# A transformer encoder layer with two feed-forwards, retention and sparse attention

A Trainium2 kernel in Tile, and a series of changes to it. Each change is traced through the code, then its result is given.

The kernel runs a gated feed-forward, a block of projections that feeds retention heads and masked attention, an output projection and a second feed-forward, with a residual and a layer norm after each part. In the projections, matmul operands are split into a high and a low float32r part, and each product is the sum of three matmuls in PSUM; scalar and vector instructions empty the banks and, with gpsimd ones, prepare the next operands. Large tiles share the 34 slots of tag "u", most weights pass through "wr" and "wh", and scratch tiles use "s" and "t". Side work such as conditioning, indexing, top-k, retention, attention and the spill of the residual to DRAM is written as generators that `tick()` resumes between groups of matmuls. Loads are chained in code order, as are the matmuls and transposes, and Tile derives the remaining waits from the accesses to each tile.

## The inputs

The reference program's inputs, by name, type and shape:

~~~text
x_prompt: float32 [1, 512, 1024]
x_sample: float32 [1, 32, 1024]
c_prompt: float32 [1, 1024]
c_sample: float32 [1, 1024]
cache_k: float32 [1, 1, 512, 8, 64]
cache_v: float32 [1, 1, 512, 8, 64]
cache_idx_k: float32 [1, 1, 512, 64]
state_ret: float32 [1, 1, 4, 128, 128]
w_cond: float32 [1, 1024, 9216]
b_cond: float32 [1, 9216]
ffn1_w_gate: float32 [1, 1024, 2816]
ffn1_w_up: float32 [1, 1024, 2816]
ffn1_w_down: float32 [1, 2816, 1024]
ln1_g: float32 [1, 1024]
ln1_b: float32 [1, 1024]
w_in: float32 [1, 1024, 4168]
w_out: float32 [1, 1024, 1024]
ln2_g: float32 [1, 1024]
ln2_b: float32 [1, 1024]
ffn2_w_gate: float32 [1, 1024, 2816]
ffn2_w_up: float32 [1, 1024, 2816]
ffn2_w_down: float32 [1, 2816, 1024]
ln3_g: float32 [1, 1024]
ln3_b: float32 [1, 1024]
~~~

## The kernel

This version passes the check below. Parts that the changes do not touch are left out, as marked.

~~~python
import math
from contextlib import ExitStack
import numpy as np
import concourse.bass as bass
import concourse.tile as tile
from concourse import mybir
from concourse._compat import with_exitstack
F32 = mybir.dt.float32
FR = mybir.dt.float32r
I32 = mybir.dt.int32
AF = mybir.ActivationFunctionType
ALU = mybir.AluOpType
NOSYNC = mybir.DependencyInfo(mybir.DependencyClass.NoSync, mybir.DependencyReason.DATA)
P = 128
D = 1024
ND = D // P
TP = 512
TS = 32
T = TP + TS
HT = T // 2
FF = 2816
NF = FF // P
ALPHA = 2.0 ** 0.25
EPS = 1e-5
NEG = -1e30
MARK = -3.4e38
GAM = [1.0 - 2.0 ** (-5.0 - h) for h in range(4)]
HALVES = ((0, HT), (HT, T))
SEGS = ((((0, HT), 0),), (((HT, TP), 0), ((TP, T), 1)))
DOWN_G = ((0, 8), (8, 15), (15, 22))
AHEAD = 2
@with_exitstack
def encoder_layer_kernel(ctx, tc, xT, cT, wc1, w_cond, b_condT, lnp, w_gu1, w_dn1, w_in, w_out, w_gu2, w_dn2,
                         ckT, cv, cikT, s0, cmat, ropes, dec, csm,
                         yT, akT, avT, ikT, st_p, st_s):
    nc = tc.nc
    ctx.enter_context(nc.allow_low_precision("operands are split exactly into two float32r parts"))
    const = ctx.enter_context(tc.tile_pool(name="const", bufs=1))
    up = ctx.enter_context(tc.tile_pool(name="up", bufs=34))
    wr = ctx.enter_context(tc.tile_pool(name="wr", bufs=3))
    wh = ctx.enter_context(tc.tile_pool(name="wh", bufs=4))
    sp = ctx.enter_context(tc.tile_pool(name="sp", bufs=4))
    sm = ctx.enter_context(tc.tile_pool(name="sm", bufs=4))
    pp = ctx.enter_context(tc.tile_pool(name="pp", bufs=4, space=bass.MemoryType.PSUM))
    def unit(name, dt=F32):
        return up.tile([P, 2, T], dt, name=name, tag="u")
    def scr(name, shape=None, dt=F32):
        return sp.tile(shape or [P, T], dt, name=name, tag="s", bufs=3)
    def half_scr(name, shape=None):
        return sp.tile(shape or [P, HT], F32, name=name, tag="t", bufs=4)
    def bank(tag, name):
        return pp.tile([P, 512], F32, name=name, tag=tag, bufs=dict(a=3, l=2, t=2, o=1)[tag])
    last = {}
    def ordered(kind, r):
        if kind in last:
            tc.add_manual_dep(r.ins, last[kind], NOSYNC, reason="order of issue")
        last[kind] = r.ins.name
    def load(*a):
        ordered("load", nc.sync.dma_start(*a))
    def mm(*a, **kw):
        ordered("pe", nc.tensor.matmul(*a, **kw))
    def turned(*a):
        ordered("pe", nc.tensor.transpose(*a))
# ... lines 64 to 66 left out
    def resume(job, base):
        n = next(job, None)
        if n is not None:
            jobs.append((base + n, job))
    def spawn(job):
        resume(job, now[0] + 1)
    def tick():
        now[0] += 1
        due = [j for t, j in jobs if t <= now[0]]
        jobs[:] = [x for x in jobs if x[0] > now[0]]
        for job in due:
            resume(job, now[0])
    c_sb = const.tile([P, ND, 2], F32, name="c_sb")
    load(c_sb, cT)
    cm = const.tile([P, 2 * P + 32], F32, name="cm")
    load(cm, cmat)
    ident, ones, e0 = cm[:, 0:P], cm[:, P:2 * P], cm[:, 2 * P:]
    bc = const.tile([P, 72], F32, name="bc")
    load(bc, b_condT)
    modT = const.tile([P, 2, 72], F32, name="modT")
    lp = const.tile([P, 6, ND], F32, name="lp")
    load(lp, lnp)
    cz = const.tile([P, ND, 32], F32, name="cz")
    nc.vector.memset(cz, 0.0)
    ct = const.tile([P, ND, 2], F32, name="ct")
    nc.scalar.activation(ct, c_sb, AF.Tanh, scale=0.5)
    nc.vector.tensor_scalar(ct, ct, 0.5, 0.5, op0=ALU.mult, op1=ALU.add)
    nc.vector.tensor_mul(cz[:, :, 0:2], ct, c_sb)
    def mod(r, m):
        return modT[:, r, 8 * m:8 * m + 8]
    def fetch_w(src, n, name):
        raw = wr.tile([P, ND, P], F32, name=f"wr_{name}", tag="wr")
        load(raw[:, :n, :], src)
        return raw
    def split_w(raw, n, name, lo_eng=None, pool=None, pin=False):
        if pool is None:
            hl = wh.tile([P, 2, ND, P], FR, name=f"wh_{name}", tag="wh")
            hi, lo = hl[:, 0], hl[:, 1]
        else:
            hi, lo = (pool.tile([P, ND, P], FR, name=f"wu_{name}", tag="u") for _ in range(2))
        c = nc.scalar.copy(hi[:, :n, :], raw[:, :n, :])
        if pin:
            tc.keep_in_program_order(c)
        (lo_eng or nc.gpsimd).tensor_tensor(lo[:, :n, :], raw[:, :n, :], hi[:, :n, :].bitcast(F32), op=ALU.subtract)
        return hi, lo
    def mm3(ps, hl, k, act, a, b, start, stop):
        hi, lo = hl
        mm(ps, hi[:, k, :], act[:, 0, a:b], start=start, stop=False)
        mm(ps, hi[:, k, :], act[:, 1, a:b], start=False, stop=False)
        mm(ps, lo[:, k, :], act[:, 0, a:b], start=False, stop=stop)
    stream = []
    split = []
    def ensure(n):
        while len(split) < n and stream:
            src, cnt, kw = stream.pop(0)
            split.append(split_w(fetch_w(src, cnt, "w"), cnt, "w", **kw))
    def next_w():
        ensure(1 + AHEAD)
        return split.pop(0)
    def queue_w(src, n=ND, **kw):
        stream.append((src, n, kw))
    def new_h(name):
        return [unit(f"{name}{d}", FR) for d in range(ND)]
    def k_outer(accs, act, i, step=2):
        a, b = HALVES[i]
        for k in range(ND):
            for hl, ps in accs:
                mm3(ps, hl, k, act[k], a, b, k == 0, k == ND - 1)
            if k % step == step - 1:
                tick()
    def ffn_mm(st, h, which, i):
        hls, banks = st
        if hls[which] is None:
            hls[which] = next_w()
        a, b = HALVES[i]
        ps = bank("a" if which == 0 else "lt"[i], f"gu{which}_{i}")[:, :HT]
        for k in range(ND):
            mm3(ps, hls[which], k, h[k], a, b, k == 0, k == ND - 1)
        banks[which, i] = ps
        tick()
    def ffn_act(st, hid, i):
        a, b = HALVES[i]
        pg, pu = st[1][0, i], st[1][1, i]
        t = half_scr("tnh")
        nc.scalar.activation(t, pg, AF.Tanh, scale=0.5)
        nc.vector.scalar_tensor_tensor(t, t, 1.0, pg, op0=ALU.add, op1=ALU.mult)
        nc.vector.tensor_tensor(t, t, pu, op=ALU.mult)
        nc.scalar.copy(hid[:, 0, a:b], t)
        nc.vector.tensor_tensor(hid[:, 1, a:b], t, hid[:, 0, a:b].bitcast(F32), op=ALU.subtract)
    def ffn_up(h, hid):
        st = [None, None], {}
        for which in range(2):
            for i in range(2):
                ffn_mm(st, h, which, i)
        for i in range(2):
            ffn_act(st, hid, i)
    def xv(xr, d):
        return xr[d // 2][:, d % 2, :]
    def proj_residual(act, xr, coef, order, finish, need=()):
        last = order[-1][2] - 1
        hls, banks, left = {}, {}, {}
        Q = scr("Q", [P, 2, HT])
        S = scr("S", [P, 2, HT])
        def shift(i):
# ... lines 171 to 174 left out
            pr = sp.tile([P, HT], FR, name="shr", tag="t", bufs=4)
# ... lines 176 to 182 left out
            for j in range(4):
                nc.vector.tensor_tensor(xr[j][:, :, a:b], xr[j][:, :, a:b], cb, op=ALU.subtract)
            for j in range(2):
                for e in range(2):
                    xe = xr[j][:, e, a:b]
                    if j + e == 0:
                        nc.scalar.activation(Q[:, i], xe, AF.Square)
                    else:
                        t = half_scr("sq")
                        nc.scalar.activation(t, xe, AF.Square)
# ... lines 193 to 200 left out
        def gather(d, i):
            a, b = HALVES[i]
            x = xv(xr, d)
            t = half_scr("sq")
            nc.scalar.activation(t, x[:, a:b], AF.Square)
            nc.vector.tensor_add(S[:, i], S[:, i], x[:, a:b])
            nc.vector.tensor_add(Q[:, i], Q[:, i], t)
        for d, k0, k1, i in order:
# ... lines 209 to 224 left out
            for (sa, sb), r in SEGS[i]:
                nc.vector.scalar_tensor_tensor(x[:, sa:sb], ps[:, sa - a:sb - a], coef[r][:, d:d + 1], x[:, sa:sb],
                                               op0=ALU.mult, op1=ALU.add)
            if d == 3:
                spawn(shift(i))
            if d > 3:
                if waiting[i] is None:
                    gather(d, i)
                else:
                    waiting[i].append(d)
            if d == 7:
                spawn(finish(i, S, Q))
            tick()
    def ln_half(xr, S, Q, i):
        a, b = HALVES[i]
        pm = bank("t", "pm")
        mm(pm[:, :HT], ones, S[:, i], start=True, stop=True)
        pv = bank("t", "pv")
        mm(pv[:, :HT], ones, Q[:, i], start=True, stop=True)
        v, z = half_scr("lnv"), half_scr("lnz")
        y = sp.tile([P, HT], F32, name="lny", tag="rs", bufs=2)
        nc.scalar.activation(z, pm[:, :HT], AF.Square)
        nc.vector.scalar_tensor_tensor(v, pv[:, :HT], EPS, z, op0=ALU.add, op1=ALU.subtract)
        rsqrt(v, y, z)
        m = half_scr("lnm")
        nc.scalar.copy(m, pm[:, :HT])
        mean = m.unsqueeze(1).to_broadcast([P, 2, HT])
        for j in range(4):
            nc.gpsimd.tensor_tensor(xr[j][:, :, a:b], xr[j][:, :, a:b], mean, op=ALU.subtract)
        return y
    def rsqrt(v, y, z):
        yi = y.bitcast(I32)
        nc.vector.tensor_scalar(yi, v.bitcast(I32), 1, None, op0=ALU.logical_shift_right)
        nc.vector.tensor_scalar(yi, yi, -1, 0x5F3759DF, op0=ALU.mult, op1=ALU.add)
        for _ in range(3):
            nc.vector.scalar_tensor_tensor(z, y, -0.5, y, op0=ALU.mult, op1=ALU.mult)
            nc.vector.tensor_tensor(z, z, v, op=ALU.mult)
            nc.vector.scalar_tensor_tensor(y, z, 1.5, y, op0=ALU.add, op1=ALU.mult)
    def ln_to_h(xr, G, B, name):
        hn = []
        rs = [None, None]
        def finish(i, S, Q):
            yield 1
            rs[i] = ln_half(xr, S, Q, i)
            if i == 0:
                yield 3
                ensure(4)
                hn.extend(new_h(name))
            a0 = HALVES[i][0]
            for d in range(ND):
                x, h = xv(xr, d), hn[d]
                t = half_scr("ht")
                for (a, b), r in SEGS[i]:
                    u = t[:, a - a0:b - a0]
                    nc.vector.scalar_tensor_tensor(u, x[:, a:b], G[r][:, d:d + 1], rs[i][:, a - a0:b - a0],
                                                   op0=ALU.mult, op1=ALU.mult)
                    nc.scalar.activation(h[:, 0, a:b], u, AF.Identity, bias=B[r][:, d:d + 1])
                    nc.vector.scalar_tensor_tensor(h[:, 1, a:b], u, B[r][:, d:d + 1], h[:, 0, a:b].bitcast(F32),
                                                   op0=ALU.add, op1=ALU.subtract)
        return hn, rs, finish
    def residual_next(xr, rs, al, j):
        for i, (a, b) in enumerate(HALVES):
            rb = rs[i].unsqueeze(1).to_broadcast([P, 2, HT])
            tc.keep_in_program_order(nc.gpsimd.tensor_tensor(xr[j][:, :, a:b], xr[j][:, :, a:b], rb, op=ALU.mult))
        for d in (2 * j, 2 * j + 1):
            tc.keep_in_program_order(nc.scalar.activation(xv(xr, d), xv(xr, d), AF.Identity, bias=al[1][:, d:d + 1],
                                                          scale=al[0][:, d:d + 1]))
    def small(name):
        return const.tile([P, ND], F32, name=name)
    def mod_consts(n, msh, msc, lg, lb):
        G, B = [], []
        for r in range(2):
            g, bb = small(f"G{n}{r}"), small(f"B{n}{r}")
            nc.vector.tensor_scalar(g, mod(r, msc), 1.0, None, op0=ALU.add)
            nc.vector.tensor_mul(bb, g, lb)
            nc.vector.tensor_add(bb, bb, mod(r, msh))
            nc.vector.tensor_mul(g, g, lg)
            G.append(g)
            B.append(bb)
        return G, B
    def gate_coef(n, m, c):
        out = []
        for r in range(2):
            g = small(f"C{n}{r}")
            nc.vector.tensor_scalar(g, mod(r, m), c, c, op0=ALU.mult, op1=ALU.add)
            out.append(g)
        return out
    def alpha_ln(n, lg, lb):
        ag, ab = small(f"ag{n}"), small(f"ab{n}")
        nc.vector.tensor_scalar(ag, lg, ALPHA, None, op0=ALU.mult)
        nc.vector.tensor_scalar(ab, lb, ALPHA, None, op0=ALU.mult)
        return ag, ab
    DN = [(d, *g, i) for d in range(6) for g in DOWN_G for i in range(2)]
    DN += [(6, 0, 8, 0), (6, 0, 8, 1), (6, 8, 15, 0), (6, 8, 15, 1), (6, 15, 22, 0)]
    DN += [(7, *g, 0) for g in DOWN_G] + [(6, 15, 22, 1)] + [(7, *g, 1) for g in DOWN_G]
    OUT = [(d, 0, 8, i) for i in range(2) for d in range(ND)]
    def queue_ffn(w_gu, w_dn, f0):
        for f in range(f0, NF):
            for which in range(2):
                queue_w(w_gu[f, which])
        for d in range(ND):
            for k0, k1 in DOWN_G:
                queue_w(w_dn[d][:, k0:k1, :], k1 - k0)
# ... lines 328 to 338 left out
    g1 = const.tile([P, 2, ND], F32, name="g1")
    sts = [([None, None], {}) for _ in range(2)]
    ACC = ((0, 0, 0, "a"), (0, 0, 1, "a"), (0, 1, 0, "a"), (0, 1, 1, "o"), (1, 0, 0, "t"), (1, 0, 1, "t"))
    done = [0] * len(ACC)
    def catch_up(n, top):
        f, which, i, tag = ACC[n]
        hls, banks = sts[f]
        a, b = HALVES[i]
        if top > done[n] and done[n] == 0:
            banks[which, i] = bank(tag, "gu_e")[:, :HT]
        while done[n] < top:
            k = done[n]
            mm3(banks[which, i], hls[which], k, h[k], a, b, k == 0, k == ND - 1)
            done[n] += 1
    wcs, raws = [], []
    for d in range(ND):
        for q in range(2):
            wcs.append(up.tile([P, 4, 256], F32, name="wc1", tag="u"))
# ... lines 357 to 361 left out
    for d in range(ND):
# ... lines 363 to 371 left out
        if d in (0, 1, 2, 7):
            n = min(d, 3)
            sts[n // 2][0][n % 2] = split_w(raws[n], ND, "gu_e", nc.vector if n in (1, 2) else None,
                                             up if n < 2 else None, True)
        me = half_scr("me", [P, P])
        nc.scalar.copy(me, pc[:, 0:P])
# ... lines 378 to 387 left out
        for i in range(2):
            for (a, b), r in SEGS[i]:
                sc, sh = g1[:, r, d:d + 1], modT[:, r, d:d + 1]
                nc.scalar.activation(h[d][:, 0, a:b], x[:, a:b], AF.Identity, bias=sh, scale=sc)
                f = half_scr("hf")[:, :b - a]
                nc.vector.tensor_scalar(f, x[:, a:b], sc, sh, op0=ALU.mult, op1=ALU.add)
                nc.vector.tensor_tensor(h[d][:, 1, a:b], f, h[d][:, 0, a:b].bitcast(F32), op=ALU.subtract)
        for n in range(2):
            catch_up(n, d)
    for top in (ND - 1, ND):
        for n in range(len(ACC)):
            catch_up(n, top)
    ensure(AHEAD)
    onesr = const.tile([P, P], FR, name="onesr")
    nc.vector.tensor_scalar(onesr, ones, 2.0, None, op0=ALU.mult)
    def cond_done(m, acc):
        yield 3
        pc = bank("o", "cc")
        for j in range(2):
            for r in range(2):
                g = 2 * j + r
                mm(pc[32 * g:32 * g + 32, :], e0, acc[r][:, 512 * j:512 * j + 512], start=True,
                   stop=True, tile_position=(0, 32 * g), skip_group_check=True)
        me = scr("mec", [P, 512])
        nc.scalar.copy(me, pc)
        yield 1
        pt = bank("t", "cct")
        for t in range(4):
            turned(pt[:, t * P:(t + 1) * P], me[:, t * P:(t + 1) * P], ident)
        v = pt.rearrange("p (t j r z) -> p r j t z", t=4, j=2, z=32)[:, :, :, :, 0]
        for r in range(2):
            nc.vector.tensor_tensor(modT[:, r, 8 * m:8 * m + 8].rearrange("p (j t) -> p j t", t=4), v[:, r],
                                    bc[:, 8 * m:8 * m + 8].rearrange("p (j t) -> p j t", t=4), op=ALU.add)
    def cond():
        for m in range(2, 9):
            acc = [up.tile([P, 1024], F32, name=f"ca{m}_{r}", tag="u") for r in range(2)]
            for d in range(ND):
                w = up.tile([P, 1024], F32, name=f"wc{m}_{d}", tag="u")
                load(w, w_cond[d * P:(d + 1) * P, 1024 * m:1024 * m + 1024])
                for r in range(2):
                    c = cz[:, d, r:r + 1]
                    if d == 0:
                        nc.vector.tensor_scalar(acc[r], w, c, None, op0=ALU.mult)
                    else:
                        nc.vector.scalar_tensor_tensor(acc[r], w, c, acc[r], op0=ALU.mult, op1=ALU.add)
                yield 1
            spawn(cond_done(m, acc))
    hid = []
    for f in range(NF):
        hid.append(unit("hid", FR))
        if f < 2:
            if f == 1:
                for i in range(2):
                    ffn_mm(sts[1], h, 1, i)
            for i in range(2):
                ffn_act(sts[f], hid[f], i)
        else:
            ffn_up(h, hid[f])
        if f == 1:
            for j in range(4):
                nc.gpsimd.tensor_scalar(xr[j], xr[j], ALPHA, 0.0, op0=ALU.mult, op1=ALU.add)
            spawn(cond())
    C1 = gate_coef(1, 2, 0.25)
    al1 = alpha_ln(1, lp[:, 0, :], lp[:, 1, :])
    al2 = alpha_ln(2, lp[:, 2, :], lp[:, 3, :])
    G2, B2 = mod_consts(2, 3, 4, lp[:, 0, :], lp[:, 1, :])
    h, rs, fin = ln_to_h(xr, G2, B2, "h2_")
    proj_residual(hid, xr, C1, DN, fin)
    C2 = gate_coef(2, 5, 1.0)
    C3 = gate_coef(3, 8, 0.25)
    G3, B3 = mod_consts(3, 6, 7, lp[:, 2, :], lp[:, 3, :])
    xd = nc.dram_tensor("x_spill", [4, P, 2 * T], F32, kind="Internal").ap()
    def project(evac):
        hl = next_w()
        for i, (a, b) in enumerate(HALVES):
            ps = bank("a", "in")[:, :HT]
            for k in range(ND):
                mm3(ps, hl, k, h[k], a, b, k == 0, k == ND - 1)
            evac(ps, a, b)
            tick()
    SWAP = list(range(32))
    for q_ in range(8):
        SWAP[q_], SWAP[q_ + 8] = q_ + 8, q_
    def taken(name):
        zs = unit(name)
        def evac(ps, a, b):
            nc.scalar.copy(zs[:, 0, a:b], ps)
        return zs, evac
    def rope_partial(zs, out):
        z, sw = zs[:, 0, :], zs[:, 1, :]
        nc.vector.stream_shuffle(sw, z, SWAP)
        nc.gpsimd.tensor_mul(sw, sw, tabA[:, 1, :])
        nc.vector.tensor_mul(out, z, tabA[:, 0, :])
        nc.vector.tensor_add(out, out, sw)
    def project_partial(out):
        zs, evac = taken("zs")
        project(evac)
        rope_partial(zs, out)
    def project_full(out):
        sw = scr("sw")
        def evac(ps, a, b):
            nc.scalar.copy(sw[0:64, a:b], ps[64:128])
            nc.scalar.copy(sw[64:128, a:b], ps[0:64])
            nc.vector.tensor_mul(out[:, a:b], ps, tabR[:, 0, a:b])
        project(evac)
        nc.gpsimd.tensor_mul(sw, sw, tabR[:, 1, :])
        nc.vector.tensor_add(out, out, sw)
    def other(s):
        return slice(64 - 64 * s, 128 - 64 * s)
    def own(s):
        return slice(64 * s, 64 * s + 64)
    def stack(dst, src, s):
        nc.scalar.copy(dst[own(s)], src[own(s)])
        nc.vector.tensor_tensor(dst[other(s)], src[own(s)], dst[own(s)].bitcast(F32), op=ALU.subtract)
    def spread(hi, lo, src, s):
        nc.scalar.copy(hi[own(s)], src[own(s)])
        nc.scalar.copy(hi[other(s)], src[own(s)])
        nc.gpsimd.tensor_tensor(lo[own(s)], src[own(s)], hi[own(s)].bitcast(F32), op=ALU.subtract)
        nc.vector.tensor_tensor(lo[other(s)], src[own(s)], hi[own(s)].bitcast(F32), op=ALU.subtract)
    hls = [next_w() for c in range(4)]
    misc = unit("misc")
    cs = misc[:, 0, 0:276]
    load(cs, csm)
    gk = cs[:, 0:16]
    gks = cs[:, 16:20]
    gq = cs[:, 20:148]
    sel = cs[:, 148:276]
    iqz = misc[:, 0, 288:544]
    nc.gpsimd.memset(iqz, 0.0)
    cik = misc[:, 1, 0:512]
    load(cik, cikT)
    tabA, tabR = unit("tabA"), unit("tabR")
    load(tabA, ropes[0])
    ix = unit("ix")
    ikd = ix[:, 0, :]
    zss, evs = zip(*[taken("zs") for _ in range(4)])
# ... lines 524 to 533 left out
    ISC = (8.0 ** -0.5) * (64.0 ** -0.5)
    nc.sync.dma_start(ikT, ikd[0:64, :])
    nc.scalar.copy(ikd[64:128, TP:T], ikd[0:64, TP:T])
    iks = unit("iks", FR)
    spread(iks[:, 0, 0:TP], iks[:, 1, 0:TP], ikd[:, 0:TP], 0)
    def head_weights():
        yield 0
        piw = bank("t", "piw")
        for t in range(4):
            turned(piw[:, t * P:(t + 1) * P], z[:, t * P:(t + 1) * P], ident)
        nc.vector.tensor_scalar(iw, piw.rearrange("p (t f) -> p t f", t=4)[:, :, 64:72], ISC, None, op0=ALU.mult)
        piw = bank("t", "piws")
        turned(piw[0:32, 0:P], z[:, TP:T], ident)
        for hh in range(8):
            j = hh % 4
            nc.vector.tensor_scalar(iws[32 * j:32 * j + 32, hh // 4:hh // 4 + 1], piw[0:32, 64 + hh:65 + hh], ISC,
                                    None, op0=ALU.mult)
    spawn(head_weights())
    iq = []
    def index_query(c, zs):
        q = scr("iqf")
        rope_partial(zs, q)
        st = unit("iqs", FR)
        for s in range(2):
            hh = 2 * c + s
            stack(st[:, s, 0:TP], q[:, 0:TP], s)
            nc.gpsimd.tensor_copy(iqz[own(s), 32 * hh:32 * hh + 32], q[own(s), TP:T])
        iq.append(st)
    for c in range(3):
# ... lines 563 to 565 left out
    index_query(3, zs4)
    wk = [unit("wk0"), unit("wk1")]
    wkv = wk[1].rearrange("p a t -> p (a t)")
    work = {0: wkv[:, 896:1024], 1: wk[0][:, 1, 0:256], 2: wkv[:, 0:384], 3: wkv[:, 384:896],
            's': wk[0][:, 0, :]}
    def indexer():
        nc.vector.memset(work[0], 0.0)
        nc.vector.memset(work[0][0:64, 64:128], NEG)
        flags.add(("mask", 0))
        yield 2
        for t in range(1, 4):
            L = P * (t + 1)
            acc = work[t]
            for hh in range(8):
                ps = bank("l", "isc")
                lq = iq[hh // 2][:, hh % 2, t * P:(t + 1) * P]
                mm(ps[:, :L], lq, iks[:, 0, 0:L], start=True, stop=False)
                mm(ps[:, :L], lq, iks[:, 1, 0:L], start=False, stop=True)
                rl = scr("rl")
                nc.scalar.activation(rl[:, :L], ps[:, :L], AF.Relu)
                if hh == 0:
                    nc.vector.tensor_scalar(acc, rl[:, :L], iw[:, t, hh:hh + 1], None, op0=ALU.mult)
                else:
                    nc.vector.scalar_tensor_tensor(acc, rl[:, :L], iw[:, t, hh:hh + 1], acc, op0=ALU.mult,
                                                   op1=ALU.add)
                if hh % 2:
                    yield 1
            nc.vector.memset(acc[0:64, L - 64:L], NEG)
            flags.add(("score", t))
            if t == 1:
                spawn(topk())
        psA, psB = bank("a", "iss"), bank("o", "iss2")
        for g in range(2):
            ps, p2 = bank("l", "isg"), bank("l", "isg2")
            lq = iqz[:, 128 * g:128 * g + 128]
            mm(ps, lq, cik, start=True, stop=True)
            mm(p2[:, 0:32], lq, ikd[:, TP:T], start=True, stop=True)
            rl = scr("rls")
            nc.vector.tensor_scalar(rl[:, 0:512], ps, 0.0, iws[:, g:g + 1], op0=ALU.max, op1=ALU.mult)
            nc.vector.tensor_scalar(rl[:, 512:544], p2[:, 0:32], 0.0, iws[:, g:g + 1], op0=ALU.max, op1=ALU.mult)
            yield 1
            mm(psA, sel, rl[:, 0:512], start=(g == 0), stop=(g == 1))
            mm(psB[:, 0:32], sel, rl[:, 512:544], start=(g == 0), stop=(g == 1))
        nc.scalar.copy(work['s'][:, 0:512], psA)
        nc.scalar.copy(work['s'][:, 512:544], psB[:, 0:32])
        flags.add(("score", 's'))
    def topk():
        for t, rate in ((1, 4), (2, 3), (3, 2), ('s', 2)):
            while ("score", t) not in flags:
                yield 1
            w = work[t]
            for n in range(17 if t == 's' else 16):
                m8 = sm.tile([P, 8], F32, name="m8", tag="m8")
                nc.vector.max(m8, w)
                nc.vector.match_replace(w, in_to_replace=m8, in_values=w, imm_value=MARK)
                if n % rate == rate - 1:
                    yield 1
            nc.vector.tensor_scalar(w, w, -3.3e38, NEG, op0=ALU.is_gt, op1=ALU.mult)
            if t != 's':
                L = P * (t + 1)
                nc.vector.memset(w[0:64, L - 64:L], NEG)
            flags.add(("mask", t))
    spawn(indexer())
    def spill():
        yield 8
        for j in range(4):
            residual_next(xr, rs, al1, j)
            yield 1
            nc.sync.dma_start(xd[j], xr[j].rearrange("p a t -> p (a t)"))
    spawn(spill())
    def value_chunk(V, vsm, out, flag):
        z = scr("vz")
        def evac(ps, a, b):
            nc.scalar.copy(z[:, a:b], ps)
        def turn():
            yield 1
            pt = bank("t", "vt")
            for t in range(4):
                turned(pt[:, t * P:(t + 1) * P], z[:, t * P:(t + 1) * P], ident)
            nc.scalar.copy(V, pt)
            pt = bank("t", "vts")
            turned(pt[0:32, 0:P], z[:, TP:T], ident)
            nc.vector.tensor_copy(vsm, pt[0:32, 0:P])
            yield 1
            flags.add(flag)
        project(evac)
        if out is not None:
            nc.sync.dma_start(out, z)
        spawn(turn())
    def wait_for(*need):
        while not flags.issuperset(need):
            yield 1
    load(tabR, ropes[1])
    ret = [unit(f"ret{j}") for j in range(2)]
    def retention(hh):
        qk = unit("rqk")
        q, k = qk[:, 0, :], qk[:, 1, :]
        project_full(q)
        Dm = unit("Dm")
        load(Dm[:, 0, 0:512], dec[hh])
        Dh = Dm[:, 0, 0:512]
        S0 = Dm[:, 1, 0:128]
        load(S0, s0[hh])
        so, so2 = Dm[:, 1, 128:256], Dm[:, 1, 256:384]
        ss, qs = Dm[:, 1, 384:416], Dm[:, 1, 416:448]
        nc.gpsimd.tensor_mul(qs, q[:, TP:T], gq[:, 32 * hh:32 * hh + 32])
        project_full(k)
        sa, sb = unit("rsA"), unit("rsB")
        sT = [sa[:, 0, 0:512], sa[:, 1, 0:384], sb[:, 0, 0:256], sa[:, 1, 384:512]]
        on = sb[:, 1, 0:512]
        on2 = sb[:, 0, 256:384]
        ks = sb[:, 0, 384:512]
        vu = unit("rv")
        V = vu[:, 0, 0:512]
        vsm = vu[0:32, 1, 0:P]
# ... lines 681 to 683 left out
        def side():
            yield 1
            for mt in range(4):
                if mt == 2:
                    yield 1
                n = TP - mt * P
                ps = bank("l", "rs")
                mm(ps[:, :n], k[:, mt * P:(mt + 1) * P], q[:, mt * P:TP], start=True, stop=True)
                nc.vector.tensor_mul(sT[mt], ps[:, :n], Dh[:, :n])
# ... lines 693 to 699 left out
            for mt in range(3):
                nc.scalar.activation(kt[:, mt * P:(mt + 1) * P], pk[:, mt * P:(mt + 1) * P], AF.Copy,
                                     scale=gk[:, 4 * hh + mt:4 * hh + mt + 1])
            yield from wait_for(("V", hh))
            po = bank("a", "ro")
# ... lines 705 to 716 left out
            turned(pk[0:32, P:2 * P], k[:, TP:T], ident)
            nc.scalar.activation(kt3, pk[:, 0:P], AF.Copy, scale=gk[:, 4 * hh + 3:4 * hh + 4])
            nc.scalar.activation(ks[0:32], pk[0:32, P:2 * P], AF.Copy, scale=gks[0:32, hh:hh + 1])
            yield 1
            pst = bank("l", "rst")
            for mt in range(4):
                mm(pst[:, 0:P], kt[:, mt * P:(mt + 1) * P] if mt < 3 else kt3,
                   V[:, mt * P:(mt + 1) * P], start=(mt == 0), stop=(mt == 3))
            nc.scalar.copy(so, pst[:, 0:P])
            nc.sync.dma_start(st_p[hh], so)
            ps2 = bank("l", "rst2")
            mm(ps2[:, 0:P], ks[0:32], vsm, start=True, stop=True)
            nc.vector.scalar_tensor_tensor(so2, S0, GAM[hh] ** 32, ps2[:, 0:P], op0=ALU.mult, op1=ALU.add)
            nc.sync.dma_start(st_s[hh], so2)
            yield 2
            pt = bank("t", "rot")
            for nt in range(4):
                turned(pt[:, nt * P:(nt + 1) * P], on[:, nt * P:(nt + 1) * P], ident)
            nc.scalar.activation(rt[:, 0:TP], pt, AF.Copy, scale=0.5)
            pt2 = bank("t", "rot2")
            turned(pt2[:, 0:32], on2[0:32], ident[0:32, 0:32])
            nc.scalar.activation(rt[:, TP:T], pt2[:, 0:32], AF.Copy, scale=0.5)
            flags.add(("ret", hh))
        spawn(side())
        value_chunk(V, vsm, None, ("V", hh))
    def head_norm(src, dst, n, rows):
        stt = sm.tile([P, 4, 6], F32, name="bst", tag="bst")
        mv = sm.tile([P, 4, 2], F32, name="bmv", tag="bmv")
        for j in range(n):
            nc.vector.bn_stats(stt[:rows, j, :], src[:, j, :])
            nc.vector.bn_aggr(mv[:rows, j, :], stt[:rows, j, :])
        w = sm.tile([P, 3, 4], F32, name="hnw", tag="hnw")
        nc.vector.tensor_scalar(w[:rows, 0, 0:n], mv[:rows, 0:n, 1], EPS, None, op0=ALU.add)
        rsqrt(w[:rows, 0, 0:n], w[:rows, 1, 0:n], w[:rows, 2, 0:n])
        for j in range(n):
            nc.vector.tensor_scalar(dst[:, j, :], src[:, j, :], mv[:rows, j, 0:1], w[:rows, 1, j:j + 1],
                                    op0=ALU.subtract, op1=ALU.mult)
    def softmax_rows(Pt, mx):
        nm = sm.tile([P, 1], F32, name="nm", tag="nm")
        nc.vector.tensor_scalar(nm, mx, -0.125, None, op0=ALU.mult)
        l = sm.tile([P, 1], F32, name="l", tag="l")
        nc.scalar.activation(Pt, Pt, AF.Exp, bias=nm, scale=0.125, accum_out=l)
        rl = sm.tile([P, 1], F32, name="rl", tag="rl")
        nc.vector.reciprocal(rl, l)
        nc.scalar.activation(Pt, Pt, AF.Copy, scale=rl)
    def masked(Pt, ps, bias, mx):
        nc.vector.tensor_tensor_reduce(out=Pt, in0=ps, in1=bias, scale=1.0, scalar=-3.0e38, op0=ALU.add, op1=ALU.max,
                                       accum_out=mx)
    Vs, stacks = {}, {}
    def pair_inputs(c):
        qk = unit("aqk")
        k, q = qk[:, 0, :], qk[:, 1, :]
        st = [unit("aqs", FR), unit("akh", FR), unit("akl", FR)]
        V = unit("aV")
        project_partial(k)
        nc.sync.dma_start(akT[c], k)
        for s in range(2):
            spread(st[1][:, s, 0:TP], st[2][:, s, 0:TP], k[:, 0:TP], s)
        kn = V[:, 1, 64:96]
        nc.gpsimd.tensor_copy(kn, k[:, TP:T])
        project_partial(q)
        for s in range(2):
            stack(st[0][:, s, 0:TP], q[:, 0:TP], s)
        qz = V[:, 1, 0:64]
        nc.gpsimd.memset(qz, 0.0)
        for s in range(2):
            nc.gpsimd.tensor_copy(qz[own(s), 32 * s:32 * s + 32], q[own(s), TP:T])
        Vs[c] = V
        stacks[c] = st
        value_chunk(V[:, 0, 0:512], V[0:32, 1, 128:256], avT[c], ("pair", c))
    mixed = {}
    def mixed_part(m, src, a, b):
        nc.scalar.copy(mixed[m][:, 0, a:b], src)
        nc.vector.tensor_tensor(mixed[m][:, 1, a:b], src, mixed[m][:, 0, a:b].bitcast(F32), op=ALU.subtract)
    def sample_attention(g):
        yield from wait_for(("mask", 's'), ("pair", 2 * g + 1), ("att", 2 * g + 1))
        ck = unit("ck")
        load(ck[:, :, 0:512], ckT[2 * g:2 * g + 2].rearrange("c p t -> p c t"))
        cvt = up.tile([P, 4, 256], F32, name="cvt", tag="u")
        load(cvt, cv[g])
        yield 1
        ps, p2 = bank("l", "sl"), bank("l", "sl2")
        for j in range(4):
            c = 2 * g + j // 2
            lq = Vs[c][:, 1, 32 * (j % 2):32 * (j % 2) + 32]
            mm(ps[32 * j:32 * j + 32, :], lq, ck[:, j // 2, 0:512], start=True, stop=True, tile_position=(0, 32 * j),
               skip_group_check=True)
            mm(p2[32 * j:32 * j + 32, 0:32], lq, Vs[c][:, 1, 64:96], start=True, stop=True,
               tile_position=(0, 32 * j), skip_group_check=True)
        pu = unit("Psu")
        Pt = pu[:, 0, :]
        mx = sm.tile([P, 2], F32, name="mx2", tag="mx2")
        masked(Pt[:, 0:512], ps, work['s'][:, 0:512], mx[:, 0:1])
        masked(Pt[:, 512:544], p2[:, 0:32], work['s'][:, 512:544], mx[:, 1:2])
        m = sm.tile([P, 1], F32, name="mxs", tag="mx")
        nc.vector.tensor_max(m, mx[:, 0:1], mx[:, 1:2])
        softmax_rows(Pt, m)
        yield 2
        pt, pt2 = bank("t", "spt"), bank("t", "spt2")
        for t in range(4):
            turned(pt[:, t * P:(t + 1) * P], Pt[:, t * P:(t + 1) * P], ident)
        turned(pt2[0:32, 0:P], Pt[:, 512:544], ident)
        PT = pu[:, 1, 0:512]
        nc.scalar.copy(PT, pt)
        PT2 = half_scr("PsT2", [P, P])
        nc.scalar.copy(PT2[0:32], pt2[0:32, 0:P])
        yield 1
        po = bank("l", "spo")
        for j in range(4):
            hh = 4 * g + j
            pc = po[64 * (j % 2):64 * (j % 2) + 64, 32 * (j // 2):32 * (j // 2) + 32]
            for t in range(4):
                mm(pc, cvt[:, t, 64 * j:64 * j + 64], PT[:, t * P + 32 * j:t * P + 32 * j + 32], start=(t == 0),
                   stop=False, skip_group_check=True)
            v = Vs[hh // 2][0:32, 1, 128 + 64 * (j % 2):192 + 64 * (j % 2)]
            mm(pc, v, PT2[0:32, 32 * j:32 * j + 32], start=False, stop=True, skip_group_check=True)
        for e in range(2):
            mixed_part(4 + 2 * g + e, po[:, 32 * e:32 * e + 32], TP, T)
        flags.add(("sample", g))
    def attention():
# ... lines 837 to 839 left out
        def logits(c, t):
            L = P * (t + 1)
            qs, kh, kl = stacks[c]
            for s in range(2):
# ... lines 844 to 846 left out
                mm(ps[:, :L], lq, kl[:, s, 0:L], start=False, stop=True)
                pu = unit("Pu")
                mx = sm.tile([P, 1], F32, name="mx", tag="mx")
                masked(pu[:, 0, :L], ps[:, :L], work[t], mx)
                softmax_rows(pu[:, 0, :L], mx)
                pus[c, t, s] = pu
        def turn(c, t):
            L = P * (t + 1)
            for s in range(2):
                pu = pus[c, t, s]
                pt = bank("t", "pt")
                for kt in range(t + 1):
                    turned(pt[:, kt * P:(kt + 1) * P], pu[:, 0, kt * P:(kt + 1) * P], ident)
                nc.scalar.copy(pu[:, 1, :L], pt[:, :L])
        def values(c, t):
            if t == 0:
                outs[c] = bank("o", "po")
                mixed[4 + c] = unit("mx", FR)
            po, V = outs[c], Vs[c][:, 0, 0:512]
            for s in range(2):
# ... lines 867 to 880 left out
            if pipe[2]:
                values(*pipe[2])
            if pipe[1]:
                turn(*pipe[1])
            if item:
                logits(*item)
            pipe = [item] + pipe[:2]
            yield 1
    for hh in range(4):
        retention(hh)
    spawn(attention())
    for g in range(2):
        spawn(sample_attention(g))
    for c in range(4):
        pair_inputs(c)
    for hh in range(4):
        mixed[hh] = unit("mx", FR)
        assert ("ret", hh) in flags
        rt = ret[hh // 2][:, hh % 2, :]
        def gated(ps, a, b):
            t = half_scr("rgt")
            nc.scalar.activation(t, ps, AF.Tanh, scale=0.5)
            nc.vector.scalar_tensor_tensor(t, t, 1.0, ps, op0=ALU.add, op1=ALU.mult)
            nc.vector.tensor_mul(t, t, rt[:, a:b])
            mixed_part(hh, t, a, b)
        project(gated)
    while ("att0", 3) not in flags:
        tick()
    xr = [unit(f"xq{j}") for j in range(4)]
    for j in range(4):
        load(xr[j].rearrange("p a t -> p (a t)"), xd[j])
    h, rs, fin = ln_to_h(xr, G3, B3, "h3_")
    proj_residual(mixed, xr, C2, OUT, fin, [("sample", 1)])
    hid = [unit("hid", FR), unit("hid", FR)]
    sts = [([next_w(), next_w()], {}) for f in range(2)]
    for i in range(2):
        for f in range(2):
            for which in range(2):
                sts[f][1][which, i] = bank(("aaao", "llaa")[i][2 * f + which], "gu_e")[:, :HT]
        k_outer([(sts[f][0][w], sts[f][1][w, i]) for f in range(2) for w in range(2)], h, i)
        for f in range(2):
            ffn_act(sts[f], hid[f], i)
    def residual():
        yield 2
        for j in range(4):
            residual_next(xr, rs, al2, j)
            yield 1
    spawn(residual())
    for f in range(2, NF):
        hid.append(unit("hid", FR))
        ffn_up(h, hid[f])
    def finish_out(i, S, Q):
        a, b = HALVES[i]
        if i == 0:
            yield 1
        y = ln_half(xr, S, Q, i)
        for d in range(ND):
            x = xv(xr, d)[:, a:b]
            nc.vector.scalar_tensor_tensor(x, x, lp[:, 4, d:d + 1], y, op0=ALU.mult, op1=ALU.mult)
            nc.scalar.activation(x, x, AF.Identity, bias=lp[:, 5, d:d + 1])
            nc.sync.dma_start(yT[d][:, a:b], x)
    proj_residual(hid, xr, C3, DN, finish_out)
    while jobs:
        tick()
_OUTS = [((ND, P, T), "float32"), ((4, P, T), "float32"), ((4, P, T), "float32"), ((64, T), "float32"),
# ... lines 946 to 950 left out
    def cs(rot, base):
        inv = (f(1.0) / (f(base) ** (np.arange(0, rot, 2, dtype=f) / f(rot)))).astype(f)
        ang = pos[:, None] * inv[None, :]
        return np.cos(ang).T, np.sin(ang).T
# ... lines 955 to 980 left out
def _in_columns():
    r = np.arange
    ik, iw = r(4096, 4160), r(4160, 4168)
    cols = [np.concatenate([ik, iw, ik[:56]])]
    for base in (3584, 2560, 2048, 3072, 0, 512, 1024, 1536):
        cols += [r(base + P * c, base + P * c + P) for c in range(4)]
    return cols
def kernel(x_prompt, x_sample, c_prompt, c_sample, cache_k, cache_v, cache_idx_k, state_ret,
# ... lines 989 to 992 left out
    A = np.asarray
    cmat, dec, csm = _consts()
    def blocks(w):
        w = A(w)
        k, n = w.shape[0] // P, w.shape[1] // P
        return w.reshape(k, P, n, P).transpose(2, 1, 0, 3)
    def gate_up(g, u):
        return np.stack([blocks(g[0]), blocks(u[0])], axis=1)
# ... lines 1001 to 1022 left out
    for name, a in ins.items():
        a = np.ascontiguousarray(a)
        arrays[f"in_{name}"] = a
        args.append(nc.dram_tensor(f"in_{name}", a.shape, mybir.dt.from_np(a.dtype), kind="ExternalInput").ap())
    for i, (shape, dtype) in enumerate(_OUTS):
        args.append(nc.dram_tensor(f"out_{i}", shape, mybir.dt.from_np(np.dtype(dtype)), kind="ExternalOutput").ap())
# ... lines 1029 to 1040 left out
~~~

## The check

Each version is built for the chip and then run in the instruction-level simulator with its race detector on. The run must end, and the outputs must be finite and agree with the reference within bounds. A version can fail by a data race (a PSUM bank conflict among them), a semaphore race, a deadlock, NaN or inf, wrong values, a read of memory that it has not written, or a refusal by the build. The simulator fills memory that was never written with NaN and refuses most reads of bytes that still belong to an earlier tile. Tile gives a tile its slot at its first write; tiles of one tag take their slots in the order in which the code first writes them, while other ready work may be reordered; a deadlock over slots is found when the kernel is built.

## Change 1, to the kernel above

~~~diff
--- before.py
+++ after.py
@@ -28,7 +28,7 @@
 HALVES = ((0, HT), (HT, T))
 SEGS = ((((0, HT), 0),), (((HT, TP), 0), ((TP, T), 1)))
 DOWN_G = ((0, 8), (8, 15), (15, 22))
-AHEAD = 2
+AHEAD = 3
 @with_exitstack
 def encoder_layer_kernel(ctx, tc, xT, cT, wc1, w_cond, b_condT, lnp, w_gu1, w_dn1, w_in, w_out, w_gu2, w_dn2,
                          ckT, cv, cikT, s0, cmat, ropes, dec, csm,
@@ -245,9 +245,11 @@
         y = sp.tile([P, HT], F32, name="lny", tag="rs", bufs=2)
         nc.scalar.activation(z, pm[:, :HT], AF.Square)
         nc.vector.scalar_tensor_tensor(v, pv[:, :HT], EPS, z, op0=ALU.add, op1=ALU.subtract)
-        rsqrt(v, y, z)
         m = half_scr("lnm")
         nc.scalar.copy(m, pm[:, :HT])
+        nc.vector.reciprocal(z, v)
+        nc.scalar.activation(y, z, AF.Sqrt)
+        newton(v, y, z)
         mean = m.unsqueeze(1).to_broadcast([P, 2, HT])
         for j in range(4):
             nc.gpsimd.tensor_tensor(xr[j][:, :, a:b], xr[j][:, :, a:b], mean, op=ALU.subtract)
@@ -257,9 +259,11 @@
         nc.vector.tensor_scalar(yi, v.bitcast(I32), 1, None, op0=ALU.logical_shift_right)
         nc.vector.tensor_scalar(yi, yi, -1, 0x5F3759DF, op0=ALU.mult, op1=ALU.add)
         for _ in range(3):
-            nc.vector.scalar_tensor_tensor(z, y, -0.5, y, op0=ALU.mult, op1=ALU.mult)
-            nc.vector.tensor_tensor(z, z, v, op=ALU.mult)
-            nc.vector.scalar_tensor_tensor(y, z, 1.5, y, op0=ALU.add, op1=ALU.mult)
+            newton(v, y, z)
+    def newton(v, y, z):
+        nc.vector.scalar_tensor_tensor(z, y, -0.5, y, op0=ALU.mult, op1=ALU.mult)
+        nc.vector.tensor_tensor(z, z, v, op=ALU.mult)
+        nc.vector.scalar_tensor_tensor(y, z, 1.5, y, op0=ALU.add, op1=ALU.mult)
     def ln_to_h(xr, G, B, name):
         hn = []
         rs = [None, None]
@@ -430,7 +434,7 @@
                         nc.vector.tensor_scalar(acc[r], w, c, None, op0=ALU.mult)
                     else:
                         nc.vector.scalar_tensor_tensor(acc[r], w, c, acc[r], op0=ALU.mult, op1=ALU.add)
-                yield 1
+                yield 1 if d % 4 < 3 else 2
             spawn(cond_done(m, acc))
     hid = []
     for f in range(NF):
@@ -491,7 +495,7 @@
             nc.vector.tensor_mul(out[:, a:b], ps, tabR[:, 0, a:b])
         project(evac)
         nc.gpsimd.tensor_mul(sw, sw, tabR[:, 1, :])
-        nc.vector.tensor_add(out, out, sw)
+        nc.gpsimd.tensor_add(out, out, sw)
     def other(s):
         return slice(64 - 64 * s, 128 - 64 * s)
     def own(s):
@@ -610,7 +614,7 @@
         nc.scalar.copy(work['s'][:, 512:544], psB[:, 0:32])
         flags.add(("score", 's'))
     def topk():
-        for t, rate in ((1, 4), (2, 3), (3, 2), ('s', 2)):
+        for t, rate in ((1, 3), (2, 2), (3, 1), ('s', 1)):
             while ("score", t) not in flags:
                 yield 1
             w = work[t]
@@ -748,9 +752,11 @@
         w = sm.tile([P, 3, 4], F32, name="hnw", tag="hnw")
         nc.vector.tensor_scalar(w[:rows, 0, 0:n], mv[:rows, 0:n, 1], EPS, None, op0=ALU.add)
         rsqrt(w[:rows, 0, 0:n], w[:rows, 1, 0:n], w[:rows, 2, 0:n])
+        nc.vector.scalar_tensor_tensor(w[:rows, 2, 0:n], mv[:rows, 0:n, 0], -1.0, w[:rows, 1, 0:n], op0=ALU.mult,
+                                       op1=ALU.mult)
         for j in range(n):
-            nc.vector.tensor_scalar(dst[:, j, :], src[:, j, :], mv[:rows, j, 0:1], w[:rows, 1, j:j + 1],
-                                    op0=ALU.subtract, op1=ALU.mult)
+            nc.scalar.activation(dst[:, j, :], src[:, j, :], AF.Identity, bias=w[:rows, 2, j:j + 1],
+                                 scale=w[:rows, 1, j:j + 1])
     def softmax_rows(Pt, mx):
         nm = sm.tile([P, 1], F32, name="nm", tag="nm")
         nc.vector.tensor_scalar(nm, mx, -0.125, None, op0=ALU.mult)
@@ -893,8 +899,19 @@
         spawn(sample_attention(g))
     for c in range(4):
         pair_inputs(c)
+    def reload():
+        for j in range(4):
+            load(xr[j].rearrange("p a t -> p (a t)"), xd[j])
+        yield 3
+        for j in range(4):
+            residual_next(xr, rs1, al1, j)
+            yield 1
+    rs1 = rs
     for hh in range(4):
         mixed[hh] = unit("mx", FR)
+        if hh == 1:
+            xr = [unit(f"xq{j}") for j in range(4)]
+            spawn(reload())
         assert ("ret", hh) in flags
         rt = ret[hh // 2][:, hh % 2, :]
         def gated(ps, a, b):
@@ -906,9 +923,6 @@
         project(gated)
     while ("att0", 3) not in flags:
         tick()
-    xr = [unit(f"xq{j}") for j in range(4)]
-    for j in range(4):
-        load(xr[j].rearrange("p a t -> p (a t)"), xd[j])
     h, rs, fin = ln_to_h(xr, G3, B3, "h3_")
     proj_residual(mixed, xr, C2, OUT, fin, [("sample", 1)])
     hid = [unit("hid", FR), unit("hid", FR)]
~~~

The change raises AHEAD to 3, reworks ln_half, head_norm, cond pacing, project_full and topk rates, and reloads xr during the gated projections, with residual_next called in reload. Two things are to be checked: whether each xr element passes through residual_next exactly once between ln_to_h and proj_residual, and whether the xq tiles get "u" slots without waiting on work queued behind their loads.

Let tick 0 be the moment of `spawn(indexer())`. `spill` is spawned there too. After `yield 8` it calls `residual_next(xr, rs, al1, j)` at ticks 9 to 12, and each store to `xd[j]` follows one tick later. By tick 13 `xd` holds rows already multiplied by `rs[i]`, scaled by `al1[0]` and shifted by `al1[1]`. Retention and the pairs take 24 ticks each and hh == 0 takes two, so `reload` loads `xd[j]` at tick 50. It then calls `residual_next(xr, rs1, al1, j)`, and `rs1 = rs` is the same list. Each element takes root, scale and bias twice.

At tick 50 the "u" tiles still to be read are 8 of `h`, 2 `ret`, 2 `wk`, 4 `aV`, 3 operands of pair 3, 4 of `mixed` and at most 6 `Pu`, which is 29. The samples wait for `("mask", 's')`, set at tick 54. Four xq tiles make 33 of 34, so their loads wait for nothing behind them.

`proj_residual` adds to a residual that passed through `residual_next` twice, so `yT` is wrong. Keys, values and states do not read it.

Verdict: it gives wrong values.

Result: the version gave wrong values.

~~~text
output 0 (1, 512, 1024): relative error 3.110e-02 (under 2e-2 is asked for); farthest at (0, 166, 771): 7.033244609832764 for 7.690219402313232
output 1 (1, 32, 1024): relative error 3.104e-02 (under 2e-2 is asked for); farthest at (0, 17, 890): 8.100295066833496 for 8.584321022033691
output 2 (1, 1, 512, 8, 64): relative error 3.680e-07 (under 2e-2 is asked for); farthest at (0, 0, 56, 6, 48): -1.3558690547943115 for -1.3558669090270996
output 3 (1, 1, 512, 8, 64): relative error 3.663e-07 (under 2e-2 is asked for); farthest at (0, 0, 176, 3, 31): 1.2168880701065063 for 1.2168865203857422
output 4 (1, 1, 512, 64): relative error 3.658e-07 (under 2e-2 is asked for); farthest at (0, 0, 473, 16): -1.7702887058258057 for -1.7702869176864624
[cut]
~~~

## Change 2, to the kernel above

This one passes the check and is taken as given; some later changes start from it.

~~~diff
--- before.py
+++ after.py
@@ -28,7 +28,7 @@
 HALVES = ((0, HT), (HT, T))
 SEGS = ((((0, HT), 0),), (((HT, TP), 0), ((TP, T), 1)))
 DOWN_G = ((0, 8), (8, 15), (15, 22))
-AHEAD = 2
+AHEAD = 3
 @with_exitstack
 def encoder_layer_kernel(ctx, tc, xT, cT, wc1, w_cond, b_condT, lnp, w_gu1, w_dn1, w_in, w_out, w_gu2, w_dn2,
                          ckT, cv, cikT, s0, cmat, ropes, dec, csm,
@@ -245,9 +245,11 @@
         y = sp.tile([P, HT], F32, name="lny", tag="rs", bufs=2)
         nc.scalar.activation(z, pm[:, :HT], AF.Square)
         nc.vector.scalar_tensor_tensor(v, pv[:, :HT], EPS, z, op0=ALU.add, op1=ALU.subtract)
-        rsqrt(v, y, z)
         m = half_scr("lnm")
         nc.scalar.copy(m, pm[:, :HT])
+        nc.vector.reciprocal(z, v)
+        nc.scalar.activation(y, z, AF.Sqrt)
+        newton(v, y, z)
         mean = m.unsqueeze(1).to_broadcast([P, 2, HT])
         for j in range(4):
             nc.gpsimd.tensor_tensor(xr[j][:, :, a:b], xr[j][:, :, a:b], mean, op=ALU.subtract)
@@ -257,9 +259,11 @@
         nc.vector.tensor_scalar(yi, v.bitcast(I32), 1, None, op0=ALU.logical_shift_right)
         nc.vector.tensor_scalar(yi, yi, -1, 0x5F3759DF, op0=ALU.mult, op1=ALU.add)
         for _ in range(3):
-            nc.vector.scalar_tensor_tensor(z, y, -0.5, y, op0=ALU.mult, op1=ALU.mult)
-            nc.vector.tensor_tensor(z, z, v, op=ALU.mult)
-            nc.vector.scalar_tensor_tensor(y, z, 1.5, y, op0=ALU.add, op1=ALU.mult)
+            newton(v, y, z)
+    def newton(v, y, z):
+        nc.vector.scalar_tensor_tensor(z, y, -0.5, y, op0=ALU.mult, op1=ALU.mult)
+        nc.vector.tensor_tensor(z, z, v, op=ALU.mult)
+        nc.vector.scalar_tensor_tensor(y, z, 1.5, y, op0=ALU.add, op1=ALU.mult)
     def ln_to_h(xr, G, B, name):
         hn = []
         rs = [None, None]
@@ -430,7 +434,7 @@
                         nc.vector.tensor_scalar(acc[r], w, c, None, op0=ALU.mult)
                     else:
                         nc.vector.scalar_tensor_tensor(acc[r], w, c, acc[r], op0=ALU.mult, op1=ALU.add)
-                yield 1
+                yield 1 if d % 4 < 3 else 2
             spawn(cond_done(m, acc))
     hid = []
     for f in range(NF):
@@ -491,7 +495,7 @@
             nc.vector.tensor_mul(out[:, a:b], ps, tabR[:, 0, a:b])
         project(evac)
         nc.gpsimd.tensor_mul(sw, sw, tabR[:, 1, :])
-        nc.vector.tensor_add(out, out, sw)
+        nc.gpsimd.tensor_add(out, out, sw)
     def other(s):
         return slice(64 - 64 * s, 128 - 64 * s)
     def own(s):
@@ -610,7 +614,7 @@
         nc.scalar.copy(work['s'][:, 512:544], psB[:, 0:32])
         flags.add(("score", 's'))
     def topk():
-        for t, rate in ((1, 4), (2, 3), (3, 2), ('s', 2)):
+        for t, rate in ((1, 3), (2, 2), (3, 1), ('s', 1)):
             while ("score", t) not in flags:
                 yield 1
             w = work[t]
@@ -627,10 +631,8 @@
             flags.add(("mask", t))
     spawn(indexer())
     def spill():
-        yield 8
+        yield 0
         for j in range(4):
-            residual_next(xr, rs, al1, j)
-            yield 1
             nc.sync.dma_start(xd[j], xr[j].rearrange("p a t -> p (a t)"))
     spawn(spill())
     def value_chunk(V, vsm, out, flag):
@@ -748,9 +750,11 @@
         w = sm.tile([P, 3, 4], F32, name="hnw", tag="hnw")
         nc.vector.tensor_scalar(w[:rows, 0, 0:n], mv[:rows, 0:n, 1], EPS, None, op0=ALU.add)
         rsqrt(w[:rows, 0, 0:n], w[:rows, 1, 0:n], w[:rows, 2, 0:n])
+        nc.vector.scalar_tensor_tensor(w[:rows, 2, 0:n], mv[:rows, 0:n, 0], -1.0, w[:rows, 1, 0:n], op0=ALU.mult,
+                                       op1=ALU.mult)
         for j in range(n):
-            nc.vector.tensor_scalar(dst[:, j, :], src[:, j, :], mv[:rows, j, 0:1], w[:rows, 1, j:j + 1],
-                                    op0=ALU.subtract, op1=ALU.mult)
+            nc.scalar.activation(dst[:, j, :], src[:, j, :], AF.Identity, bias=w[:rows, 2, j:j + 1],
+                                 scale=w[:rows, 1, j:j + 1])
     def softmax_rows(Pt, mx):
         nm = sm.tile([P, 1], F32, name="nm", tag="nm")
         nc.vector.tensor_scalar(nm, mx, -0.125, None, op0=ALU.mult)
@@ -893,8 +897,19 @@
         spawn(sample_attention(g))
     for c in range(4):
         pair_inputs(c)
+    def reload():
+        for j in range(4):
+            load(xr[j].rearrange("p a t -> p (a t)"), xd[j])
+        yield 3
+        for j in range(4):
+            residual_next(xr, rs1, al1, j)
+            yield 1
+    rs1 = rs
     for hh in range(4):
         mixed[hh] = unit("mx", FR)
+        if hh == 1:
+            xr = [unit(f"xq{j}") for j in range(4)]
+            spawn(reload())
         assert ("ret", hh) in flags
         rt = ret[hh // 2][:, hh % 2, :]
         def gated(ps, a, b):
@@ -906,9 +921,6 @@
         project(gated)
     while ("att0", 3) not in flags:
         tick()
-    xr = [unit(f"xq{j}") for j in range(4)]
-    for j in range(4):
-        load(xr[j].rearrange("p a t -> p (a t)"), xd[j])
     h, rs, fin = ln_to_h(xr, G3, B3, "h3_")
     proj_residual(mixed, xr, C2, OUT, fin, [("sample", 1)])
     hid = [unit("hid", FR), unit("hid", FR)]
~~~

## Change 3, on top of change 2

~~~diff
--- before.py
+++ after.py
@@ -245,11 +245,9 @@
         y = sp.tile([P, HT], F32, name="lny", tag="rs", bufs=2)
         nc.scalar.activation(z, pm[:, :HT], AF.Square)
         nc.vector.scalar_tensor_tensor(v, pv[:, :HT], EPS, z, op0=ALU.add, op1=ALU.subtract)
+        rsqrt(v, y, z)
         m = half_scr("lnm")
         nc.scalar.copy(m, pm[:, :HT])
-        nc.vector.reciprocal(z, v)
-        nc.scalar.activation(y, z, AF.Sqrt)
-        newton(v, y, z)
         mean = m.unsqueeze(1).to_broadcast([P, 2, HT])
         for j in range(4):
             nc.gpsimd.tensor_tensor(xr[j][:, :, a:b], xr[j][:, :, a:b], mean, op=ALU.subtract)
@@ -259,11 +257,9 @@
         nc.vector.tensor_scalar(yi, v.bitcast(I32), 1, None, op0=ALU.logical_shift_right)
         nc.vector.tensor_scalar(yi, yi, -1, 0x5F3759DF, op0=ALU.mult, op1=ALU.add)
         for _ in range(3):
-            newton(v, y, z)
-    def newton(v, y, z):
-        nc.vector.scalar_tensor_tensor(z, y, -0.5, y, op0=ALU.mult, op1=ALU.mult)
-        nc.vector.tensor_tensor(z, z, v, op=ALU.mult)
-        nc.vector.scalar_tensor_tensor(y, z, 1.5, y, op0=ALU.add, op1=ALU.mult)
+            nc.vector.scalar_tensor_tensor(z, y, -0.5, y, op0=ALU.mult, op1=ALU.mult)
+            nc.vector.tensor_tensor(z, z, v, op=ALU.mult)
+            nc.vector.scalar_tensor_tensor(y, z, 1.5, y, op0=ALU.add, op1=ALU.mult)
     def ln_to_h(xr, G, B, name):
         hn = []
         rs = [None, None]
@@ -434,7 +430,7 @@
                         nc.vector.tensor_scalar(acc[r], w, c, None, op0=ALU.mult)
                     else:
                         nc.vector.scalar_tensor_tensor(acc[r], w, c, acc[r], op0=ALU.mult, op1=ALU.add)
-                yield 1 if d % 4 < 3 else 2
+                yield 1
             spawn(cond_done(m, acc))
     hid = []
     for f in range(NF):
~~~

The change returns ln_half to the full rsqrt, folds newton back into its loop, and lets cond yield 1 after every step. Two things are to be checked: whether rsqrt leaves the reciprocal root of v in y before any reader of rs, and whether cond's acc and w tiles fit in the "u" slots beside xr, h and hid at the new pace.

`rsqrt(v, y, z)` stands after the line that reads `z` for the last time as the squared mean, so `z` is free as scratch. The shift and the `0x5F3759DF` line write `y` through `yi`; three passes then end in `scalar_tensor_tensor(y, z, 1.5, y, ...)`, the last write of `y` before `return y`. Every reader takes the tile after that return: the `G` products in `finish`, `residual_next` in `reload` and `residual`, and the products in `finish_out`. Tile orders them behind the write, and with two "rs" slots neither half is replaced before the next norm.

Count ticks from `spawn(cond())`. One block a tick puts the start of group 8 at tick 49, and group 7's `acc` pair stays until its matmuls at tick 53. `ffn_up` gives four ticks per f, so at tick 49 `hid` has 14 written tiles: 4 `xr`, 8 `h`, 14 `hid`, 4 `acc` and 1 `w` make 31. `hid[14]` after tick 52 makes at most 32, the peak while `cond` holds slots. The last `w` comes at tick 56 and the last pair is read at tick 61, with 31 held. `xr`, `h` and all 22 of `hid` then fill exactly 34.

Verdict: it passes the check.

Result: the version passed the check.

## Change 4, on top of change 2

~~~diff
--- before.py
+++ after.py
@@ -245,11 +245,9 @@
         y = sp.tile([P, HT], F32, name="lny", tag="rs", bufs=2)
         nc.scalar.activation(z, pm[:, :HT], AF.Square)
         nc.vector.scalar_tensor_tensor(v, pv[:, :HT], EPS, z, op0=ALU.add, op1=ALU.subtract)
+        rsqrt(v, y, z)
         m = half_scr("lnm")
         nc.scalar.copy(m, pm[:, :HT])
-        nc.vector.reciprocal(z, v)
-        nc.scalar.activation(y, z, AF.Sqrt)
-        newton(v, y, z)
         mean = m.unsqueeze(1).to_broadcast([P, 2, HT])
         for j in range(4):
             nc.gpsimd.tensor_tensor(xr[j][:, :, a:b], xr[j][:, :, a:b], mean, op=ALU.subtract)
~~~

The change makes ln_half call rsqrt, ahead of the copy into m, instead of reciprocal, Sqrt and one newton step; newton stays as rsqrt's loop body. Two things are to be checked: whether three newton passes from the integer seed bring y within the bounds, and whether v, z and m get and release their "t" slots without a circular wait.

The shift acts on the bits of `v`, and the next line forms the constant minus the shifted word. The Trainium skill, "VectorE: DVE Perf Modes", states that the engine computes in fp32 and that integers are exact only below 2^24. Near 2^30 the word is therefore rounded to steps of at most 128, about 1.5e-5 of the mantissa range, against a seed error of some 3.5e-2. Each `newton` pass turns a relative error e into about 1.5 e². Three passes give 1.8e-3, 5e-6 and then less than fp32 rounding, far inside the bounds.

Tag "t" has `bufs=4`. `z` is first written by the Square, `v` by the line after it and `m` by the copy from `pm`, so a norm takes three slots. `rsqrt` opens no further "t" tile, and `y` lies in "rs". `v` and `z` end with the third pass, which needs only `y`; `m` ends with four gpsimd subtractions that touch `xr`. The `sq` and `ht` tiles are read by the lines beside their writes. In the printed lines of a norm only `z` waits for a later "t" tile, `v`, and the three tiles fit in the four slots, so the waits likely form no circle.

Verdict: it passes the check.

Result: the version passed the check.

## Change 5, to the kernel above

~~~diff
--- before.py
+++ after.py
@@ -893,8 +893,19 @@
         spawn(sample_attention(g))
     for c in range(4):
         pair_inputs(c)
+    def reload():
+        for j in range(4):
+            load(xr[j].rearrange("p a t -> p (a t)"), xd[j])
+        yield 3
+        for j in range(4):
+            residual_next(xr, rs1, al1, j)
+            yield 1
+    rs1 = rs
     for hh in range(4):
         mixed[hh] = unit("mx", FR)
+        if hh == 1:
+            xr = [unit(f"xq{j}") for j in range(4)]
+            spawn(reload())
         assert ("ret", hh) in flags
         rt = ret[hh // 2][:, hh % 2, :]
         def gated(ps, a, b):
@@ -906,9 +917,6 @@
         project(gated)
     while ("att0", 3) not in flags:
         tick()
-    xr = [unit(f"xq{j}") for j in range(4)]
-    for j in range(4):
-        load(xr[j].rearrange("p a t -> p (a t)"), xd[j])
     h, rs, fin = ln_to_h(xr, G3, B3, "h3_")
     proj_residual(mixed, xr, C2, OUT, fin, [("sample", 1)])
     hid = [unit("hid", FR), unit("hid", FR)]
~~~

The change allocates the xq tiles at the second gated projection and spawns a reload job that loads them from xd and runs residual_next; spill is untouched. Two things are to be checked: whether the xq tiles get "u" slots without waiting on work queued behind their loads, and whether each xr element passes through residual_next exactly once before proj_residual.

The xq loads enter the chain of `ordered("load", ...)` at hh == 1, ahead of that projection's `next_w()`. With `AHEAD = 2`, `ensure(1 + AHEAD)` at hh == 0 has already requested the weights for hh 0, 1 and 2, so among the gated weights only the one for hh 3 stands behind them. The matmuls of hh 1 go on, as do the reads of `ret[0]` and of the earlier `Pu` tiles that return slots. This place does not decide.

Let tick 0 be the moment of `spawn(spill())`. `spill` still has `yield 8` and `residual_next(xr, rs, al1, j)`, run at ticks 9 to 12; its stores end at tick 13. Retention and pairs take 48 ticks and hh == 0 two, so `reload` reads `xd[j]` at tick 50, when it holds the product with `rs[i]`, scaled by `al1[0]` and shifted by `al1[1]`. `reload` then calls `residual_next(xr, rs1, al1, j)` with the same list and the same constants. No printed line undoes the first pass. Each element passes twice, `proj_residual` adds to that, and `yT` carries a wrong residual, while keys, values and states come from `h`.

Verdict: it gives wrong values.

Result: the version gave wrong values.

~~~text
output 0 (1, 512, 1024): relative error 3.110e-02 (under 2e-2 is asked for); farthest at (0, 166, 771): 7.03324556350708 for 7.690219402313232
output 1 (1, 32, 1024): relative error 3.104e-02 (under 2e-2 is asked for); farthest at (0, 17, 890): 8.100295066833496 for 8.584321022033691
output 2 (1, 1, 512, 8, 64): relative error 3.704e-07 (under 2e-2 is asked for); farthest at (0, 0, 166, 4, 37): -2.4961254596710205 for -2.4961233139038086
output 3 (1, 1, 512, 8, 64): relative error 3.684e-07 (under 2e-2 is asked for); farthest at (0, 0, 176, 3, 31): 1.2168880701065063 for 1.2168865203857422
output 4 (1, 1, 512, 64): relative error 3.684e-07 (under 2e-2 is asked for); farthest at (0, 0, 219, 13): -1.9053303003311157 for -1.905332326889038
[cut]
~~~

## Change 6, to the kernel above

~~~diff
--- before.py
+++ after.py
@@ -748,9 +748,11 @@
         w = sm.tile([P, 3, 4], F32, name="hnw", tag="hnw")
         nc.vector.tensor_scalar(w[:rows, 0, 0:n], mv[:rows, 0:n, 1], EPS, None, op0=ALU.add)
         rsqrt(w[:rows, 0, 0:n], w[:rows, 1, 0:n], w[:rows, 2, 0:n])
+        nc.vector.scalar_tensor_tensor(w[:rows, 2, 0:n], mv[:rows, 0:n, 0], -1.0, w[:rows, 1, 0:n], op0=ALU.mult,
+                                       op1=ALU.mult)
         for j in range(n):
-            nc.vector.tensor_scalar(dst[:, j, :], src[:, j, :], mv[:rows, j, 0:1], w[:rows, 1, j:j + 1],
-                                    op0=ALU.subtract, op1=ALU.mult)
+            nc.scalar.activation(dst[:, j, :], src[:, j, :], AF.Identity, bias=w[:rows, 2, j:j + 1],
+                                 scale=w[:rows, 1, j:j + 1])
     def softmax_rows(Pt, mx):
         nm = sm.tile([P, 1], F32, name="nm", tag="nm")
         nc.vector.tensor_scalar(nm, mx, -0.125, None, op0=ALU.mult)
~~~

The change makes head_norm compute minus mean times reciprocal root into w[:rows, 2, 0:n] and normalise with a scalar-engine Identity activation instead of a vector tensor_scalar. Two things are to be checked: whether w[:rows, 2, 0:n] is free of rsqrt's scratch use when overwritten, and whether scale times src plus bias equals the normalised value on every row written to dst.

`rsqrt` receives `w[:rows, 0, 0:n]` as v, `w[:rows, 1, 0:n]` as y and `w[:rows, 2, 0:n]` as z. In each of its three passes z is written, multiplied by v and read for the last time by `scalar_tensor_tensor(y, z, 1.5, y, ...)`. The new line stands after the call, reads the mean from `mv[:rows, 0:n, 0]` and the finished y, and writes slice 2. No line reads the old z afterwards, and Tile orders this write behind the last read of the same bytes. The slice is free.

The new line stores mean × (-1.0) × y for all n columns. For each j below n the activation takes `scale=w[:rows, 1, j:j + 1]` and `bias=w[:rows, 2, j:j + 1]`, one value per partition over the same rows as the statistics. The Trainium skill, "ScalarE: Activation LUTs", states that scale and bias are applied as one fused multiply-add in fp32. Identity leaves src·y - mean·y, which is (src - mean)·y up to fp32 rounding. Tile makes the scalar engine wait for the vector writes of `w`, so each row of `dst` gets its normalised value.

Verdict: it passes the check.

Result: the version passed the check.
